# A change to a kernel

A Trainium2 kernel in raw Bass. Each change is traced through the code before it is run; then its result is given, and at the end why.

## The inputs

From the reference program:

~~~python
D_MODEL = 1024
BATCH = 1
SEQ = 1024
DEPTH = 2
GRID_W = 64
D_ATTN = D_MODEL // 2
D_HGRN = D_MODEL // 4
D_CONV = D_MODEL - D_ATTN - D_HGRN
HEAD_DIM = 64
N_HEADS = D_ATTN // HEAD_DIM
N_KV_HEADS = 2
KV_GROUP = N_HEADS // N_KV_HEADS
ROPE_THETA = 10000.0
Q_BLOCK = 128
HGRN_HEAD_DIM = 64
HGRN_HEADS = D_HGRN // HGRN_HEAD_DIM
HGRN_CHUNK = 64
F_MIN = 1e-6
CONV_WIDTH = 31
CONV_PAD = (CONV_WIDTH - 1) // 2
D_FF = ((8 * D_MODEL // 3 + 255) // 256) * 256
EPS = 1e-6
LN_EPS = 1e-5
SPLITS = (D_ATTN, N_KV_HEADS * HEAD_DIM, N_KV_HEADS * HEAD_DIM,
          D_HGRN, D_HGRN, D_HGRN, D_HGRN, D_HGRN, D_CONV, D_CONV)
D_IN_PROJ = int(sum(SPLITS))
SPLIT_IDX = tuple(int(c) for c in np.cumsum(SPLITS)[:-1])
kernel_name = "hybrid_attn_hgrn2_conformer_encoder"
_drawn_inputs = setup_inputs
def setup_inputs(seed: int = 0) -> dict:
    key = jax.random.key(seed)
    ks = jax.random.split(key, 24)
    f32 = jnp.float32
    def gain(k, shape):
        return 1.0 + 0.02 * jax.random.normal(k, shape, f32)
    def bias(k, shape):
        return 0.02 * jax.random.normal(k, shape, f32)
    def dense(k, shape, fan_in):
        return jax.random.normal(k, shape, f32) * fan_in ** -0.5
    return {
        "x": jax.random.normal(ks[0], (BATCH, SEQ, D_MODEL), f32),
        "mix_norm_w": gain(ks[1], (DEPTH, D_MODEL)),
        "w_in": dense(ks[2], (DEPTH, D_MODEL, D_IN_PROJ), D_MODEL),
        "q_norm_w": gain(ks[3], (DEPTH, HEAD_DIM)),
        "k_norm_w": gain(ks[4], (DEPTH, HEAD_DIM)),
        "hgrn_lb_logits": 0.5 * jax.random.normal(ks[5], (DEPTH, 2, D_HGRN), f32),
        "hgrn_gnorm_w": gain(ks[6], (DEPTH, HGRN_HEAD_DIM)),
        "conv_dw_w": dense(ks[7], (DEPTH, CONV_WIDTH, D_CONV), CONV_WIDTH),
        "conv_dw_b": bias(ks[8], (DEPTH, D_CONV)),
        "conv_ln_w": gain(ks[9], (DEPTH, D_CONV)),
        "conv_ln_b": bias(ks[10], (DEPTH, D_CONV)),
        "conv_pw_w": dense(ks[11], (DEPTH, D_CONV, D_CONV), D_CONV),
        "conv_pw_b": bias(ks[12], (DEPTH, D_CONV)),
        "attn_out_norm_w": gain(ks[13], (DEPTH, D_ATTN)),
        "conv_out_norm_w": gain(ks[14], (DEPTH, D_CONV)),
        "w_out": dense(ks[15], (DEPTH, D_MODEL, D_MODEL), D_MODEL),
        "ffn_norm_w": gain(ks[16], (DEPTH, D_MODEL)),
        "w_gate": dense(ks[17], (DEPTH, D_MODEL, D_FF), D_MODEL),
        "w_up": dense(ks[18], (DEPTH, D_MODEL, D_FF), D_MODEL),
        "w_down": dense(ks[19], (DEPTH, D_FF, D_MODEL), D_FF),
    }
def setup_inputs(seed=0):
    import zlib
    import numpy as np
    out = dict(_drawn_inputs(seed))
    spreads = {}
    factors = {'q_norm_w': 4.278,
     'k_norm_w': 4.7,
     'hgrn_gnorm_w': 8.0,
     'conv_ln_w': 4.287,
     'conv_ln_b': 4.122,
     'attn_out_norm_w': 3.235,
     'conv_out_norm_w': 5.447,
     'ffn_norm_w': 3.748,
     'conv_pw_b': 4.9}
    for name, (base, spread) in spreads.items():
        noise = np.random.default_rng([zlib.crc32(name.encode()), seed]).standard_normal(out[name].shape)
        drawn = base * np.exp(spread * noise) if base else spread * noise
        out[name] = __import__('jax').numpy.asarray(drawn.astype(out[name].dtype))
    for name, factor in factors.items():
        out[name] = (out[name] * factor).astype(out[name].dtype)
    return out
~~~

## The kernel

This version passes the check below. Parts that the changes do not touch are left out, as marked.

~~~python
from contextlib import ExitStack
import numpy as np
import concourse.bass as bass
from concourse import mybir
ALU = mybir.AluOpType
ACT = mybir.ActivationFunctionType
AX = mybir.AxisListType
F32 = mybir.dt.float32
F32R = mybir.dt.float32r
U8 = mybir.dt.uint8
U32 = mybir.dt.uint32
BF16 = mybir.dt.bfloat16
P = 128
DEPTH = 2
S = 1024
D = 1024
KT = D // P
HALF = 512
HD = 64
D_ATTN, D_HGRN, D_CONV = 512, 256, 256
N_KV = 2
GRID_W = 64
ROPE_THETA = 10000.0
CONV_WIDTH = 31
PAD = CONV_WIDTH // 2
D_FF = 2816
FT = D_FF // P
# ... lines 28 to 35 stand in the diff
            6, 7, 12, 13,
            14, 15)
GROUPS = (8, 8, 6)
N_IN, N_OUT = len(IN_ORDER), D // P
JOBS = N_IN + N_OUT + sum(2 * g + N_OUT for g in GROUPS)
JOB_OUT = N_IN
JOB_FFN = JOB_OUT + N_OUT
# ... lines 43 to 51 left out
def build(nc, x_in, w8, w6, vecs, lb_in, pw_in, consts, cos_sin_in, masks_in, y):
    with ExitStack() as ctx:
        base = [16512]
        def at(name, offset, shape, dt=F32):
            return nc.alloc_sbuf_tensor_at(name, shape, dt, offset=offset)
        def sb(name, shape, dt=F32, size=4):
            off = base[0]
            n = size
            for d in shape[1:]:
                n *= d
            base[0] += (n + 31) // 32 * 32
            return at(name, off, shape, dt)
        def sem(name):
            return ctx.enter_context(nc.semaphore(name))
        X0 = base[0]
        X = sb("x_res", [P, KT, S])
        H0 = base[0]
        HH = sb("h_hi", [P, KT, S], F32R)
        HL = sb("h_lo", [P, KT, S], F32R)
        WR = sb("w_raw", [P, 2, KT, P])
        WH = sb("w_hi", [P, 2, KT, P], F32R)
        WL = sb("w_lo", [P, 2, KT, P], F32R)
        cst = sb("consts", [P, NCONST])
        vec_all = sb("vec_all", [P, DEPTH, NVEC])
# ... lines 76 to 82 stand in the diff
        lb = sb("lb", [P, 8])
        small = sb("small", [P, 16])
        negmax = sb("negmax", [P, 64])
# ... lines 86 to 92 stand in the diff
        AL = at("act_lo", A0 + 32768, [P, 8, S], F32R)
        T0 = at("tmp0", A0 + 65792, [P, S])
        T1 = at("tmp1", A0 + 65792 + 4096, [P, S])
        cos_sin = at("cos_sin", A0 + 65792, [P, 2, S])
        cos, sin = cos_sin[:, 0, :], cos_sin[:, 1, :]
# ... lines 98 to 104 stand in the diff
        SN = at("gate_k", A0 + 8448 + 16384, [P, 4, S])
        QV = at("hgrn_qv", A0 + 8448 + 32768, [P, 4, S])
        G = at("hgrn_g", A0 + 8448 + 49152, [P, 2, S])
        QKV = at("qkv", X0, [P, 6, S])
        CA = at("conv_acc", X0 + 24576, [P, 2, S])
        RQ = at("rope_rs", A0 + 8448, [P, S])
# ... lines 111 to 130 stand in the diff
        KLL = at("k_lo", off, [P, N_KV, S], F32R); off += 8192
        QS = at("q_stack", off, [P, 2, HALF], F32R); off += 4096
        assert off <= H0 + 65536 - 8192
        off = A0 + 8448
        VST = at("v_stack", off, [P, KT, N_KV, 2, HD], F32R); off += 8192
        PTH = at("pt_hi", off, [P, 2, HALF], F32R); off += 4096
        PTL = at("pt_lo", off, [P, 2, HALF], F32R); off += 4096
# ... lines 138 to 142 left out
        B01 = ctx.enter_context(nc.psum_tensor("b01", [P, 2, HALF], F32))
        B23 = ctx.enter_context(nc.psum_tensor("b23", [P, 2, HALF], F32))
        B45 = ctx.enter_context(nc.psum_tensor("b45", [P, 2, HALF], F32))
        B67 = ctx.enter_context(nc.psum_tensor("b67", [P, 2, HALF], F32))
        JP = (B01, B23)
        def flat(t):
            return t[:, :, :].rearrange("p a b -> p (a b)")
# ... lines 150 to 170 left out
        s_rsq = sem("rope_square")
        s_rst = sem("rope_stat")
        s_rrt = sem("rope_root")
        s_rn = sem("rope_normed")
        s_rr = sem("rope_rotated")
        s_rd = sem("rope_done")
        s_dw = sem("dw_step")
# ... lines 178 to 197 stand in the diff
        s_kq = sem("k_split_hi")
        s_kl2 = sem("k_split_lo")
        s_kd = sem("k_dup")
        s_vt = sem("v_transposed")
        s_vh = sem("v_hi")
        s_vl = sem("v_lo")
        s_qh = sem("q_hi")
        s_ql2 = sem("q_lo")
        s_as = sem("attn_scores")
        s_mx = sem("attn_max")
        s_ex = sem("attn_exp")
        s_ri = sem("attn_rinv")
        s_pn = sem("attn_p_pool")
        s_pm = sem("attn_p_dve")
        s_pt = sem("attn_pt")
        s_pth = sem("attn_pt_hi")
        s_ptl = sem("attn_pt_lo")
        s_pv = sem("attn_pv")
        s_ot = sem("attn_o_lo")
        s_oo = sem("attn_o_done")
        def wait_alone(eng, s, value):
# ... lines 219 to 231 stand in the diff
            sp.dma_start(X[:, :, :], x_in).then_inc(s_x, 16)
            for dst, src in ((cst[:], consts), (vec_all[:], vecs), (lbl[:], lb_in), (pw_all[:], pw_in),
                             (mask_f32[:], masks_in)):
                sp.dma_start(dst, src).then_inc(s_const, 16)
            for s in counters:
                sp.sem_inc(s, 1)
# ... lines 238 to 240 left out
            def stream(l, jobs, first_job, first_block, src):
                kt = src.shape[2] // P
                view = src.rearrange("j p (k c) -> j p k c", k=kt)
                with sp.Fori(0, jobs // 2) as j:
                    for slot in range(2):
                        blk = first_block + 2 * j + slot
# ... lines 247 to 261 left out
        def _(pool):
            pool.memset(small[:, 8:9], 0.0).then_inc(s_split, 1)
            pool.memset(small[:, 9:10], 0.0).then_inc(s_split, 1)
            def split(slot, job):
                ge(pool, s_whi, job + 1)
                pool.tensor_tensor(WL[:, slot, :, :], WR[:, slot, :, :], WH[:, slot, :, :].bitcast(F32),
                                   ALU.subtract).then_inc(s_split, 1)
            split(0, 0)
            def splits(l, first_job, jobs):
                with pool.Fori(0, jobs // 2) as j:
                    split(1, l * JOBS + first_job + 2 * j + 1)
                    split(0, l * JOBS + first_job + 2 * j + 2)
            with pool.Fori(0, DEPTH) as l:
# ... lines 275 to 293 stand in the diff
                    pool.tensor_scalar(PB[:, u % 2, 0, :], PB[:, u % 2, 0, :], rinv[:, n:n + 1], None,
                                       ALU.mult).then_inc(s_pn, 1)
                splits(l, JOB_OUT, N_OUT)
                first = JOB_FFN
                pairs = 0
                for gi, g in enumerate(GROUPS):
                    with pool.Fori(0, g) as j:
# ... lines 301 to 304 left out
                        pool.tensor_tensor(AL[:, bass.ds(j, 1), :].rearrange("p o s -> p (o s)"), T1[:, :],
                                           AH[:, bass.ds(j, 1), :].rearrange("p o s -> p (o s)").bitcast(F32),
                                           ALU.subtract).then_inc(s_al, 1)
# ... lines 308 to 311 left out
        def _(act):
            def round_hi(slot, job, count, done):
                act.wait_ge(s_raw[slot], count)
                ge(act, s_job, done)
                act.copy(WH[:, slot, :, :], WR[:, slot, :, :]).then_inc(s_whi, 1)
            round_hi(0, 0, 16, 0)
            def next_hi(par, pair, job):
                ge(act, s_job, job)
                if par == 0:
                    act.wait_ge(s_raw[1], (pair + 1) * 16)
                    act.copy(WH[:, 1, :, :], WR[:, 1, :, :]).then_inc(s_whi, 1)
                else:
                    act.wait_ge(s_raw[0], (pair + 2) * 16)
                    act.copy(WH[:, 0, :, :], WR[:, 0, :, :]).then_inc(s_whi, 1)
# ... lines 326 to 332 left out
            def norm_hi(l, n):
                ge(act, s_stat, l * 2 + n + 1)
                act.activation(RS[:, :], flat(B45), ACT.Sqrt, bias=small[:, 1:2], scale=1.0 / D).then_inc(s_root, 1)
# ... lines 336 to 357 left out
            act.activation(lbl[:, :, :], lbl[:, :, :], ACT.Exp).then_inc(s_lbe, 1)
            with act.Fori(0, DEPTH) as l:
                norm_hi(l, 0)
                act.dma_start(cos_sin[:, :, :], cos_sin_in).then_inc(s_rope, 16)
                def to_qkv(j, par, ps):
                    act.copy(QKV[:, bass.ds(2 * j + par, 1), :].rearrange("p o s -> p (o s)"), ps).then_inc(s_free[par], 1)
# ... lines 364 to 370 left out
                for t in range(5):
                    ge(act, s_rst, l * 5 + t)
                    act.activation(RQ2[:, :], QKV[:, t, :], ACT.Square).then_inc(s_rsq, 1)
                    ge(act, s_rst, l * 5 + t + 1)
                    ge(act, s_rn, l * 5 + t)
                    act.activation(RQ[:, :], flat(B45), ACT.Sqrt, bias=small[:, 2:3] if t < 4 else small[:, 1:2],
                                   scale=1.0 if t < 4 else 1.0 / HD).then_inc(s_rrt, 1)
                def gates(j, par, ps):
                    i = bass.ds(2 * j + par, 1)
                    act.activation(SF[:, i, :].rearrange("p o s -> p (o s)"), ps, ACT.Sigmoid)
                    act.activation(SN[:, i, :].rearrange("p o s -> p (o s)"), ps, ACT.Sigmoid,
                                   scale=-1.0).then_inc(s_free[par], 1)
                ge(act, s_rd, l * 5 + 5)
                job_pairs(l, 10, 4, gates, gates)
                def to_qv(j, par, ps):
                    act.copy(QV[:, bass.ds(2 * j + par, 1), :].rearrange("p o s -> p (o s)"), ps).then_inc(s_free[par], 1)
                job_pairs(l, 14, 4, to_qv, to_qv)
                def to_g(j, par, ps):
                    act.activation(G[:, par, :], ps, ACT.Silu).then_inc(s_free[par], 1)
                job_pairs(l, 18, 2, to_g, to_g)
# ... lines 391 to 420 stand in the diff
                    act.activation(NR[:, t, :], flat(ps), ACT.Sqrt, bias=small[:, 1:2],
                                   scale=1.0 / HD).then_inc(s_ta, 1)
                ge(act, s_tv, tv + 2)
                act.activation(SQT[:, 0:2, :], CA[:, :, :], ACT.Square).then_inc(s_ta, 1)
                ge(act, s_tp, tp + 4)
                act.activation(NR[:, 0, :], flat(B23), ACT.Sqrt, bias=small[:, 3:4],
                               scale=1.0 / D_CONV).then_inc(s_ta, 1)
# ... lines 428 to 431 left out
                ins.then_inc(s_ta, 1)
# ... lines 433 to 437 left out
                ins.then_inc(s_ta, 1)
                ge(act, s_tp, tp + 6)
                act.activation(NR[:, 0, :], flat(B01), ACT.Sqrt, bias=small[:, 1:2],
                               scale=1.0 / D_CONV).then_inc(s_ta, 1)
                act.drain()
                for g in range(N_KV):
                    act.copy(KHH[64 * g:64 * g + 64, g, :], QKV[64 * g:64 * g + 64, 4, :]).then_inc(s_kq, 1)
                act.drain()
                for g in range(N_KV):
                    o = 64 - 64 * g
                    act.copy(KHH[o:o + 64, g, :], KHH[64 * g:64 * g + 64, g, :].bitcast(F32)).then_inc(s_kd, 1)
                ge(act, s_kl2, l * 2 + 2)
                for g in range(N_KV):
                    o = 64 - 64 * g
                    act.copy(KLL[o:o + 64, g, :], KLL[64 * g:64 * g + 64, g, :].bitcast(F32)).then_inc(s_kd, 1)
                ge(act, s_vt, l + 1)
                act.copy(VST[:, :, :, 0, :], B67[:, :, :].rearrange("p a (b g e) -> p (a b) g e", g=N_KV, e=HD)).then_inc(s_vh, 1)
                def q_hi(u):
# ... lines 456 to 459 left out
                    act.copy(QS[r, u % 2, :], QKV[r, t, h * HALF:(h + 1) * HALF]).then_inc(s_qh, 1)
# ... lines 461 to 491 left out
                act.activation(SQT[:, :, :], QKV[:, 0:4, :], ACT.Square).then_inc(s_ta, 1)
                for n, (k, src) in enumerate(MIX):
                    if n == 4:
                        ge(act, s_tp, tp + 7)
                        act.activation(NR[:, 0, :], flat(B45), ACT.Sqrt, bias=small[:, 1:2],
                                       scale=1.0 / D_ATTN).then_inc(s_ta, 1)
# ... lines 498 to 501 left out
                    act.copy(HH[:, k, :], src).then_inc(s_mh, 1)
# ... lines 503 to 505 left out
                first, pairs = JOB_FFN, 0
                for gi, g in enumerate(GROUPS):
                    with act.Fori(0, g) as j:
# ... lines 509 to 513 left out
                        act.activation(T0[:, :], flat(B01), ACT.Silu).then_inc(s_free[0], 1)
# ... lines 515 to 517 left out
                        act.copy(AH[:, bass.ds(j, 1), :].rearrange("p o s -> p (o s)"), T1[:, :]).then_inc(s_ah, 1)
# ... lines 519 to 528 left out
        def _(dve):
            SUB, MUL, ADD = ALU.subtract, ALU.mult, ALU.add
            def mul(out, a, b):
                return dve.tensor_tensor(out, a, b, MUL)
            dve.memset(small[:, 1:2], EPS)
            dve.memset(small[:, 2:3], EPS * HD)
# ... lines 535 to 542 stand in the diff
                dve.drain()
                ge(dve, s_sq, i + 1)
                dve.tensor_tensor(ACC[:, :], ACC[:, :], SQ[:, :], ADD).then_inc(s_acc, 1)
            dve.wait_ge(s_x, 16)
            for k in range(KT):
# ... lines 548 to 558 left out
            dve.tensor_copy(small[:, 8:9], ll[:, 0, 0:1]).then_inc(s_small, 1)
# ... lines 560 to 605 left out
            with dve.Fori(0, DEPTH) as l:
# ... lines 607 to 618 left out
                def glu(j, par, ps):
                    ge(dve, s_free[0], l * (JOBS // 2) + 3 + j + 1)
                    u = U[:, bass.ds(j, 1), PAD:PAD + S].rearrange("p o s -> p (o s)")
                    dve.tensor_tensor(u, ps, u, MUL).then_inc(s_free[1], 1)
                job_pairs(l, 6, 4, None, glu)
                dve.wait_ge(s_rope, (l + 1) * 16)
                for t in range(5):
# ... lines 626 to 629 left out
                    dve.scalar_tensor_tensor(src, src, col("qn" if t < 4 else "kn"), RQ[:, :], MUL, MUL).then_inc(s_rn, 1)
# ... lines 631 to 634 left out
                    dve.tensor_tensor(src, src, RT[:, :], ADD).then_inc(s_rd, 1)
                dve.drain()
                for w in range(CONV_WIDTH):
                    for t in range(2):
# ... lines 639 to 645 left out
                        ins.then_inc(s_dw, 1)
                dve.drain()
                for par in range(2):
                    ge(dve, s_free[par], l * (JOBS // 2) + 7)
                for dt in range(4):
                    dve.tensor_scalar(SF[:, dt, :], SF[:, dt, :], lb[:, 4 + dt:5 + dt], lb[:, dt:dt + 1], MUL, ADD)
                    dve.tensor_scalar(SN[:, dt, :], SN[:, dt, :], lb[:, 4 + dt:5 + dt], None, MUL)
# ... lines 653 to 660 stand in the diff
                for dt in range(4):
                    run = SF[:, dt, :] if dt < 2 else SF[:, dt, ::-1]
# ... lines 663 to 729 stand in the diff
                dve.reciprocal(NR[:, :, :], NR[:, :, :])
                dve.drain()
                dve.scalar_tensor_tensor(HO[:, :, :], HO[:, :, :], col("hgn"), NR[:, :, :], MUL, MUL)
                dve.drain()
                mul(HO[:, :, :], HO[:, :, :], G[:, :, :]).then_inc(s_tv, 1)
                ge(dve, s_tp, tp + 3)
                for t in range(2):
                    ins = dve.scalar_tensor_tensor(CA[:, t, :], flat(B01), -1.0 / D_CONV, CA[:, t, :], MUL, ADD)
                ins.then_inc(s_tv, 1)
# ... lines 739 to 743 left out
                ins.then_inc(s_tv, 1)
# ... lines 745 to 749 left out
                ins.then_inc(s_tv, 1)
                dve.drain()
                ge(dve, s_kq, l * 2 + 2)
                for g in range(N_KV):
                    r = slice(64 * g, 64 * g + 64)
                    dve.tensor_tensor(KLL[r, g, :], QKV[r, 4, :], KHH[r, g, :].bitcast(F32), SUB).then_inc(s_kl2, 1)
                ge(dve, s_vh, l + 1)
                dve.tensor_tensor(VST[:, :, :, 1, :], B67[:, :, :].rearrange("p a (b g e) -> p (a b) g e", g=N_KV, e=HD),
                                  VST[:, :, :, 0, :].bitcast(F32), SUB).then_inc(s_vl, 1)
                def q_lo(u):
# ... lines 760 to 762 left out
                    dve.tensor_tensor(QS[o, u % 2, :], QKV[r, t, h * HALF:(h + 1) * HALF],
                                      QS[r, u % 2, :].bitcast(F32), SUB).then_inc(s_ql2, 1)
                def o_sum(u):
                    t, par, h = u // 4, (u // 2) % 2, u % 2
                    ge(dve, s_ot, l * 16 + u + 1)
                    dve.tensor_tensor(QKV[64 * par:64 * par + 64, t, h * HALF:(h + 1) * HALF],
                                      B67[0:64, u % 2, :], OT[:, :], ADD).then_inc(s_oo, 1)
                def normalise(n):
                    ge(dve, s_ex, l * 64 + n + 1)
                    dve.reciprocal(rinv[:, n:n + 1], rowsum[:, n:n + 1]).then_inc(s_ri, 1)
# ... lines 773 to 824 left out
                first, pairs = JOB_FFN, 0
# ... lines 826 to 843 left out
        def _(pe):
# ... lines 845 to 849 left out
            def jobs(l, first, count, xh, xl, order, s_k, k0, each=None):
                with pe.Fori(0, count // 2) as j:
                    for par in range(2):
# ... lines 853 to 855 left out
                        last = len(order) - 1
# ... lines 857 to 869 left out
            with pe.Fori(0, DEPTH) as l:
# ... lines 871 to 874 left out
                for t in range(6):
                    if t < 5:
# ... lines 877 to 879 left out
                        full(B45, head_ones, RQ2[:, :]).then_inc(s_rst, 1)
                    if t > 0:
                        ge(pe, s_rn, l * 5 + t)
                        ge(pe, s_rd, l * 5 + t - 1)
                        full(B67, rot, QKV[:, t - 1, :]).then_inc(s_rr, 1)
                jobs(l, 10, 4, HH, HL, order, s_hl, l * 16)
                jobs(l, 14, 4, HH, HL, order, s_hl, l * 16)
# ... lines 887 to 930 stand in the diff
                full(B67, head_ones, SQT[:, 1, :]).then_inc(s_tp, 1)
                ge(pe, s_dw, (l + 1) * 2 * CONV_WIDTH)
                full(B01, ones, CA[:, 0, :], True, False)
                full(B01, ones, CA[:, 1, :], False, True).then_inc(s_tp, 1)
                ge(pe, s_ta, ta + 4)
                full(B23, ones, SQT[:, 0, :], True, False)
                full(B23, ones, SQT[:, 1, :], False, True).then_inc(s_tp, 1)
# ... lines 938 to 941 left out
                ins.then_inc(s_tp, 1)
                ge(pe, s_ta, ta + 7)
                full(B01, ones, SQT[:, 0, :], True, False)
                full(B01, ones, SQT[:, 1, :], False, True).then_inc(s_tp, 1)
# ... lines 946 to 948 left out
                ins.then_inc(s_vt, 1)
                ge(pe, s_ta, ta + 8)
                ge(pe, s_kd, (l + 1) * 4)
                def pv(v, kt):
# ... lines 953 to 963 left out
                    ins.then_inc(s_pv, 1)
                for u in range(18):
                    v = u - 1
                    for m in range(4):
# ... lines 968 to 978 left out
                        if 0 <= v < 16:
                            for kt in (2 * m, 2 * m + 1):
# ... lines 981 to 989 left out
                                ins.then_inc(s_pt, 1)
# ... lines 991 to 999 left out
                ins.then_inc(s_tp, 1)
# ... lines 1001 to 1003 left out
                first, pairs = JOB_FFN, 0
# ... lines 1005 to 1010 left out
def _tables():
# ... lines 1012 to 1015 left out
    half = HD // 2
# ... lines 1017 to 1024 left out
                a = h * 64 + q * 32 + i
                rot[a + 16, a] = -1.0
                rot[a, a + 16] = 1.0
    ones = np.ones((P, P), f)
    heads = np.zeros((P, P), f)
    heads[:64, :64] = heads[64:, 64:] = 1.0
# ... lines 1031 to 1043 stand in the diff
    from concourse.bass_utils import run_bass_kernel_spmd
    a = {k: np.asarray(v) for k, v in inputs.items()}
    def blocks(w, cols=None, rows=KT):
        n = w.shape[1] // P
        b = w.reshape(rows, P, n, P).transpose(2, 1, 0, 3).reshape(n, P, rows * P)
        return b if cols is None else b[list(cols)]
# ... lines 1050 to 1069 left out
    consts, cos_sin, masks = _tables()
# ... lines 1071 to 1087 left out
~~~

## The check

Each version is built for the chip and then run in the instruction-level simulator with its race detector on. The run must end, and the outputs must be finite and agree with the reference within bounds. A version can fail by a data race, a semaphore race, a deadlock, NaN or inf, wrong values, a read of memory that it has not written, or a refusal by the build. The simulator fills memory that was never written with NaN and refuses most reads of bytes that still belong to an earlier tile. The race detector takes semaphore waits and drains, with what follows from them, as order. Queue order serves between TensorE's matmuls and transposes, except in the row-tile case below; on another engine it does not order a compute instruction's write after an earlier compute instruction's read, whatever the distance. It also counts as data races, when nothing orders them, two engines on one PSUM bank and 32-partition quadrant, reads included; two matmuls from different row tiles of one tiling mode into one bank and quadrant; and two Pool instructions in which different Q7 cores both read or both write the same 16 partitions, the cores being counted from each operand's start partition. A wait on an engine's compute instruction covers its earlier compute instructions. Most reads of SBUF or PSUM bytes last written under another tensor's name are refused, padding included.

## Change 1, to the kernel above

~~~diff
--- before.py
+++ after.py
@@ -28,8 +28,10 @@
 EPS, LN_EPS, F_MIN = 1e-6, 1e-5, 1e-6
 C = 128
 NC = S // C
-LEVELS = 6
-BLOCKS = (128, 64, 32, 16, 8)
+STEPS = 2 * NC
+LEAF = 8
+BLOCKS = (128, 64, 32, 16)
+Q_START, Q_LEAF, RECT, K_LEAF, K_END, V_SLOT, SLOTS = 0, 1, 2, 6, 7, 8, 9
 IN_ORDER = (0, 1, 2, 3, 4, 5,
             18, 16, 19, 17,
             8, 9, 10, 11,
@@ -76,7 +78,7 @@
         vec = sb("vec", [P, NVEC])
         pw_all = sb("pw_all", [P, DEPTH, 2 * D_CONV])
         pw = sb("pw", [P, 2, D_CONV])
-        masks = sb("masks", [P, 2, LEVELS, C], U8, 1)
+        masks = sb("masks", [P, 2, 3, C], U8, 1)
         keep = sb("keep", [P, S], BF16, 2)
         lbl = sb("lb_logits", [P, DEPTH, 4])
         lb_all = sb("lb_all", [P, DEPTH, 8])
@@ -86,7 +88,7 @@
         rowsum = sb("rowsum", [P, 64])
         rinv = sb("rinv", [P, 64])
         state = sb("state", [P, 4, P])
-        dec = sb("dec", [P, 2, 2])
+        dec = sb("dec", [P, 4, 2])
         rot, ones, head_ones, ident = (cst[:, i * P:(i + 1) * P] for i in range(4))
         A0 = base[0]
         AH = at("act_hi", A0, [P, 8, S], F32R)
@@ -98,7 +100,7 @@
         SQ, ACC = T0, T1
         RS = at("rs", A0, [P, S])
         HT = at("h_tmp", A0 + 4096, [P, 3, S])
-        mask_f32 = at("mask_f32", A0, [P, 2, LEVELS, C])
+        mask_f32 = at("mask_f32", A0, [P, 2, 3, C])
         UW = 1056
         U = at("conv_u", A0, [P, 2, UW])
         SF = at("gate_b", A0 + 8448, [P, 4, S])
@@ -111,20 +113,13 @@
         RT = at("rope_t", A0 + 8448 + 4096, [P, S])
         RQ2 = at("rope_sq", A0 + 8448 + 8192, [P, S])
         off = H0
-        EX, QL, KL, KIN, QB, TOK, MS = [], [], [], [], [], [], []
-        for d in range(2):
-            EX.append(at(f"ex{d}", off, [P, 2, 7, C])); off += 7168
-            QL.append(at(f"ql{d}", off, [P, 2, LEVELS, C])); off += 6144
-            KL.append(at(f"kl{d}", off, [P, 2, LEVELS, C])); off += 6144
-            KIN.append(at(f"kin{d}", off, [P, 4, C])); off += 2048
-            QB.append(at(f"qb{d}", off, [P, 2, C])); off += 1024
-            TOK.append(at(f"tok{d}", off, [P, 4, C])); off += 2048
-            MS.append(at(f"ms{d}", off, [P, 4, C])); off += 2048
-        E2 = []
-        for d in range(2):
-            E2.append(at(f"e2{d}", off, [P, 2, 2, C])); off += 2048
-        HO = at("hgrn_o", off, [P, 2, S]); off += 8192
-        assert off <= H0 + 65536
+        EX, TOK, MS = [], [], []
+        for b in range(4):
+            EX.append(at(f"ex{b}", off, [P, SLOTS, 2, C])); off += SLOTS * 1024
+            TOK.append(at(f"tok{b}", off, [P, 2, 2, C])); off += 2048
+            MS.append(at(f"ms{b}", off, [P, 2, 2, C])); off += 2048
+        off = H0 + 65536 - 8192
+        HO = at("hgrn_o", off, [P, 2, S])
         off = H0
         PB = at("probs", off, [P, 2, 4, S]); off += 32768
         KHH = at("k_hi", off, [P, N_KV, S], F32R); off += 8192
@@ -178,20 +173,21 @@
         s_gf = sem("gate_f")
         s_gl = sem("gate_log")
         s_gb = sem("gate_sum")
-        s_d = [sem("diff_fw"), sem("diff_bw")]
-        s_e = [sem("exp_fw"), sem("exp_bw")]
-        s_ql = [sem("ql_fw"), sem("ql_bw")]
-        s_kl = [sem("kl_fw"), sem("kl_bw")]
-        s_tr = [sem("tr_fw"), sem("tr_bw")]
-        s_tok = [sem("tok_fw"), sem("tok_bw")]
+        s_hd = sem("hgrn_diff")
+        s_pd = sem("hgrn_diff_pool")
+        s_he = sem("hgrn_exp")
+        s_qm = sem("hgrn_q_mul")
+        s_km = sem("hgrn_k_mul")
+        s_tr = sem("hgrn_transposed")
+        s_tok = sem("hgrn_tok")
         s_sc = sem("hgrn_scores")
-        s_cp = sem("hgrn_scores_taken")
-        s_ho = [sem("ho_fw"), sem("ho_bw")]
-        s_hof = [sem("ho_taken_fw"), sem("ho_taken_bw")]
+        s_rc = sem("hgrn_halves_copied")
+        s_cp = sem("hgrn_masked_copied")
+        s_ho = sem("hgrn_out")
+        s_st = sem("hgrn_state")
         s_ta = sem("tail_act")
         s_tv = sem("tail_dve")
         s_tp = sem("tail_pe")
-        s_kv = [sem("kv_fw"), sem("kv_bw")]
         s_mf = sem("mix_attn_f32")
         s_mh = sem("mix_hi")
         s_ml = sem("mix_lo")
@@ -219,13 +215,22 @@
             eng.wait_ge(s, value)
             eng.sem_inc(s_passed, 1)
         counters = [s_whi, s_job, *s_free, s_acc, s_sq, s_stat, s_root, s_ht, s_hh, s_hl, s_ah, s_al, s_small, s_lbe,
-                    s_rsq, s_rst, s_rrt, s_rn, s_rr, s_rd, s_dw, s_gf, s_gl, s_gb, *s_d, *s_e, *s_ql, *s_kl, *s_tr,
-                    *s_tok, s_sc, *s_ho, *s_hof, s_ta, s_tv, s_tp, *s_kv, s_mf, s_mh, s_ml, s_kq, s_kl2, s_kd, s_vt,
-                    s_vh, s_vl, s_qh, s_ql2, s_as, s_mx, s_ex, s_ri, s_pn, s_pm, s_pt, s_pth, s_ptl, s_pv, s_ot, s_oo]
+                    s_rsq, s_rst, s_rrt, s_rn, s_rr, s_rd, s_dw, s_gf, s_gl, s_gb, s_hd, s_pd, s_he, s_qm, s_km, s_tr,
+                    s_tok, s_sc, s_rc, s_cp, s_ho, s_st, s_ta, s_tv, s_tp, s_mf, s_mh, s_ml, s_kq, s_kl2, s_kd,
+                    s_vt, s_vh, s_vl, s_qh, s_ql2, s_as, s_mx, s_ex, s_ri, s_pn, s_pm, s_pt, s_pth, s_ptl, s_pv, s_ot,
+                    s_oo]
         def ge(eng, s, count):
             eng.wait_ge(s, count + 1)
         def ge_alone(eng, s, count):
             wait_alone(eng, s, count + 1)
+        def tokens(j, b):
+            n, d = 2 * j + b // 2, b % 2
+            start = n * C if d == 0 else S - C - n * C
+            return start, start + C - 1 if d == 0 else start
+        def halves(ap, size, d, later):
+            v = ap.rearrange("p t (n q) -> p t n q", q=size)
+            upper = later == (d == 0)
+            return v[:, :, :, size // 2:] if upper else v[:, :, :, :size // 2]
         block = ctx.enter_context(nc.Block())
         @block.sync
         def _(sp):
@@ -275,19 +280,45 @@
                 splits(l, 0, N_IN)
                 ge(pool, s_gb, l + 1)
                 ge_alone(pool, s_job, l * JOBS + N_IN)
-                with pool.Fori(0, NC) as i:
-                    for d in range(2):
-                        n = l * NC + i
-                        tok = bass.ds(i * C, C) if d == 0 else bass.ds(S - C - i * C, C)
-                        ge(pool, s_ho[d], n)
-                        ge_alone(pool, s_e[d], n + 1)
-                        for t in range(2):
-                            pool.tensor_tensor(KL[d][:, t, :, :], EX[d][:, t, 1:7, :],
-                                               SN[:, 2 * d + t, tok].unsqueeze(1).to_broadcast([P, LEVELS, C]),
-                                               ALU.mult)
-                        pool.tensor_tensor(KIN[d][:, 0:2, :], E2[d][:, 0, :, :], SN[:, 2 * d:2 * d + 2, tok], ALU.mult)
-                        pool.tensor_tensor(QB[d][:, :, :], E2[d][:, 1, :, :], QV[:, 0:2, tok], ALU.mult)
-                        pool.tensor_copy(KIN[d][:, 2:4, :], QV[:, 2:4, tok]).then_inc(s_kl[d], 1)
+                def exponents(j, b):
+                    start, last = tokens(j, b)
+                    d = b % 2
+                    f = SF[:, 2 * d:2 * d + 2, bass.ds(start, C)]
+                    blocks = f.rearrange("p t (n q) -> p t n q", q=LEAF)
+                    mid = LEAF // 2 - 1 + d
+                    pool.tensor_tensor(EX[b][:, K_LEAF, :, :].rearrange("p t (n q) -> p t n q", q=LEAF),
+                                       blocks[:, :, :, mid:mid + 1].to_broadcast([P, 2, C // LEAF, LEAF]), blocks,
+                                       ALU.subtract)
+                    pool.tensor_tensor(EX[b][:, K_END, :, :],
+                                       SF[:, 2 * d:2 * d + 2, bass.ds(last, 1)].to_broadcast([P, 2, C]), f,
+                                       ALU.subtract).then_inc(s_pd, 1)
+                def keys(j, b):
+                    start, _ = tokens(j, b)
+                    d, tok = b % 2, bass.ds(start, C)
+                    k = SN[:, 2 * d:2 * d + 2, tok]
+                    ge_alone(pool, s_he, l * STEPS + 4 * j + b + 1)
+                    pool.tensor_copy(EX[b][:, V_SLOT, :, :], QV[:, 2:4, tok])
+                    pool.tensor_tensor(EX[b][:, K_LEAF:K_END + 1, :, :], EX[b][:, K_LEAF:K_END + 1, :, :],
+                                       k.unsqueeze(1).to_broadcast([P, 2, 2, C]), ALU.mult)
+                    for z, size in enumerate(BLOCKS):
+                        part = halves(EX[b][:, RECT + z, :, :], size, d, False)
+                        ins = pool.tensor_tensor(part, part, halves(k, size, d, False), ALU.mult)
+                    ins.then_inc(s_km, 1)
+                for b in range(3):
+                    exponents(0, b)
+                keys(0, 0)
+                keys(0, 1)
+                def step(j, b, ahead):
+                    if b + 3 < ahead:
+                        ge_alone(pool, s_ho, l * STEPS + 4 * j + b)
+                        exponents(j + (b + 3) // 4, (b + 3) % 4)
+                    if b + 2 < ahead:
+                        keys(j + (b + 2) // 4, (b + 2) % 4)
+                with pool.Fori(0, STEPS // 4 - 1) as j:
+                    for b in range(4):
+                        step(j, b, 8)
+                for b in range(4):
+                    step(STEPS // 4 - 1, b, 4)
                 for u in range(16):
                     n = u * 4
                     ge_alone(pool, s_ri, l * 64 + n + 1)
@@ -391,30 +422,39 @@
                 act.drain()
                 ge(act, s_gf, l + 1)
                 act.activation(SF[:, :, :], SF[:, :, :], ACT.Ln).then_inc(s_gl, 1)
-                with act.Fori(0, NC) as i:
-                    for d in range(2):
-                        n = l * NC + i
-                        start = i * C if d == 0 else S - C - i * C
-                        tok = bass.ds(start, C)
-                        last = bass.ds(start + C - 1 if d == 0 else start, 1)
-                        ge(act, s_d[d], n + 1)
-                        ge(act, s_hof[d], n)
-                        act.activation(EX[d][:, :, 6, :], EX[d][:, :, 0, :], ACT.Exp)
-                        act.activation(EX[d][:, :, 1:6, :], EX[d][:, :, 1:6, :], ACT.Exp, scale=-1.0)
-                        act.activation(E2[d][:, 0, :, :], E2[d][:, 0, :, :], ACT.Exp, scale=-1.0)
-                        act.activation(E2[d][:, 1, :, :], SF[:, 2 * d:2 * d + 2, tok], ACT.Exp)
-                        act.activation(dec[:, d, :].unsqueeze(2), SF[:, 2 * d:2 * d + 2, last], ACT.Exp)
-                        act.drain()
-                        act.activation(EX[d][:, :, 0, :], EX[d][:, :, 0, :], ACT.Exp, scale=-1.0).then_inc(s_e[d], 1)
-                    for d in range(2):
-                        n = l * NC + i
-                        ge(act, s_tr[d], n + 1)
-                        ge(act, s_ho[d], n)
-                        act.copy(flat(TOK[d]), B67[:, d, :]).then_inc(s_tok[d], 1)
+                def decays(j, b):
+                    start, last = tokens(j, b)
+                    d, k = b % 2, l * STEPS + 4 * j + b
+                    ge(act, s_hd, k + 1)
+                    ge(act, s_pd, k + 1)
+                    act.activation(EX[b][:, Q_LEAF:K_END + 1, :, :], EX[b][:, Q_LEAF:K_END + 1, :, :], ACT.Exp)
+                    act.activation(dec[:, b, :].unsqueeze(2), SF[:, 2 * d:2 * d + 2, bass.ds(last, 1)], ACT.Exp)
+                    act.activation(EX[b][:, Q_START, :, :], SF[:, 2 * d:2 * d + 2, bass.ds(start, C)],
+                                   ACT.Exp).then_inc(s_he, 1)
+                for b in range(3):
+                    decays(0, b)
+                def step(j, b, ahead):
+                    d, k = b % 2, l * STEPS + 4 * j + b
+                    ge(act, s_tr, k + 1)
+                    act.copy(TOK[b][:, :, :, :].rearrange("p a t c -> p (a t c)"), B67[:, 1, :]).then_inc(s_tok, 1)
+                    ge(act, s_sc, 3 * k + 1)
+                    for z, size in ((0, 128), (1, 64)):
+                        for first in range(0, C, size):
+                            lo, hi = slice(first, first + size // 2), slice(first + size // 2, first + size)
+                            r, c = (lo, hi) if d == 0 else (hi, lo)
+                            ins = act.copy(MS[b][r, :, :, c], B01[r, :, 2 * z * C:2 * (z + 1) * C].rearrange(
+                                "p a (t c) -> p a t c", t=2)[:, :, :, c])
+                    ins.then_inc(s_rc, 1)
+                    if b + 3 < ahead:
+                        decays(j + (b + 3) // 4, (b + 3) % 4)
+                with act.Fori(0, STEPS // 4 - 1) as j:
+                    for b in range(4):
+                        step(j, b, 8)
+                for b in range(4):
+                    step(STEPS // 4 - 1, b, 4)
                 act.drain()
                 ta, tv, tp = l * 10, l * 4, l * 7
-                ge(act, s_hof[0], (l + 1) * NC)
-                ge(act, s_hof[1], (l + 1) * NC)
+                ge(act, s_st, (l + 1) * STEPS)
                 act.activation(SQT[:, 0:2, :], HO[:, :, :], ACT.Square).then_inc(s_ta, 1)
                 for t, ps in ((0, B45), (1, B67)):
                     ge(act, s_tp, tp + 1 + t)
@@ -535,8 +575,6 @@
             dve.memset(small[:, 3:4], LN_EPS)
             dve.memset(small[:, 4:5], 0.0)
             dve.memset(ACC[:, :], 0.0)
-            dve.memset(small[:, 5:6], 0.0).then_inc(s_cp, 1)
-            dve.memset(small[:, 6:7], 0.0).then_inc(s_cp, 1)
             dve.drain()
             dve.memset(small[:, 7:8], 0.0).then_inc(s_small, 1)
             def add_square(i):
@@ -653,8 +691,8 @@
                 dve.drain()
                 dve.tensor_scalar(SF[:, :, :], SF[:, :, :], F_MIN, None, ALU.max).then_inc(s_gf, 1)
                 ge(dve, s_job, l * JOBS + N_IN)
-                for d in range(2):
-                    dve.memset(MS[d][:, :, :], 0.0)
+                for b in range(4):
+                    dve.memset(MS[b][:, :, :, :], 0.0)
                 dve.memset(HO[:, :, :], 0.0)
                 dve.memset(state[:, :, :], 0.0)
                 ge(dve, s_gl, l + 1)
@@ -663,67 +701,72 @@
                     ins = dve.tensor_tensor_scan(run, keep[:, :], run, 0.0, MUL, ADD)
                 dve.drain()
                 dve.memset(small[:, 7:8], 0.0).then_inc(s_gb, 1)
-                with dve.Fori(0, NC) as i:
-                    n = l * NC + i
-                    for d in range(2):
-                        start = i * C if d == 0 else S - C - i * C
-                        tok = bass.ds(start, C)
-                        b = SF[:, 2 * d:2 * d + 2, tok]
-                        ge_alone(dve, s_kl[d], n)
-                        nb = C // 4
-                        bb = b.rearrange("p t (n q) -> p t n q", q=4)
-                        ref = bb[:, :, :, 1 + d:2 + d].to_broadcast([P, 2, nb, 4])
-                        dve.tensor_tensor(EX[d][:, :, 0, :].rearrange("p t (n q) -> p t n q", q=4), ref, bb, SUB)
-                        for lev, size in enumerate(BLOCKS):
-                            nb = C // size
-                            bb = b.rearrange("p t (n q) -> p t n q", q=size)
-                            at_ref = size // 2 - 1 + d
-                            ref = bb[:, :, :, at_ref:at_ref + 1].to_broadcast([P, 2, nb, size])
-                            dve.tensor_tensor(EX[d][:, :, 1 + lev, :].rearrange("p t (n q) -> p t n q", q=size),
-                                              bb, ref, SUB)
-                        last = bass.ds(start + C - 1 if d == 0 else start, 1)
-                        dve.tensor_tensor(E2[d][:, 0, :, :], b, SF[:, 2 * d:2 * d + 2, last].to_broadcast([P, 2, C]), SUB)
-                        dve.drain()
-                        bits = EX[d][:, :, 1:6, :].bitcast(U32)
-                        dve.tensor_scalar(bits, bits, 0x7FFFFFFF, None, ALU.bitwise_and).then_inc(s_d[d], 1)
-                    for d in range(2):
-                        start = i * C if d == 0 else S - C - i * C
-                        tok = bass.ds(start, C)
-                        ge(dve, s_e[d], n + 1)
-                        for t in range(2):
-                            ins = mul(QL[d][:, t, :, :], EX[d][:, t, 0:6, :],
-                                      QV[:, t, tok].unsqueeze(1).to_broadcast([P, LEVELS, C]))
-                        ins.then_inc(s_ql[d], 1)
-                    for d in range(2):
-                        ge(dve, s_ho[d], n)
-                        for half in range(2):
-                            blk = n * 4 + 2 * d + half
-                            for c in range(6):
-                                z, t = c // 2, c % 2
-                                if z == 0:
-                                    ge(dve, s_sc, blk * 2 + t + 1)
-                                wait_alone(dve, s_cp, blk * 6 + c + 1)
-                                dve.copy_predicated(
-                                    MS[d][:, 2 * t:2 * t + 2, :],
-                                    masks[:, d, 3 * half + z, :].unsqueeze(1).to_broadcast([P, 2, C]),
-                                    JP[t][:, :, z * C:(z + 1) * C]).then_inc(s_cp, 1)
-                    for d in range(2):
-                        start = i * C if d == 0 else S - C - i * C
-                        tok = bass.ds(start, C)
-                        ge(dve, s_ho[d], n + 1)
-                        ps = B45[:, d, 0:2 * C].rearrange("p (t c) -> p t c", t=2)
-                        dve.tensor_tensor(HO[:, :, tok], ps, HO[:, :, tok], ADD)
-                        for p in range(2):
-                            r, c = slice(64 * p, 64 * p + 64), slice(64 * p, 64 * p + 64)
-                            mul(state[r, 2 * d:2 * d + 2, c], state[r, 2 * d:2 * d + 2, c],
-                                dec[r, d, :].unsqueeze(2).to_broadcast([64, 2, 64]))
-                        dve.drain()
-                        for p in range(2):
-                            r, c = slice(64 * p, 64 * p + 64), slice(64 * p, 64 * p + 64)
-                            kv = B67[r, d, 0:2 * P].rearrange("p (t c) -> p t c", t=2)[:, :, c]
-                            ins = dve.tensor_tensor(state[r, 2 * d:2 * d + 2, c], kv, state[r, 2 * d:2 * d + 2, c], ADD)
-                        dve.drain()
-                        dve.memset(small[:, 7:8], 0.0).then_inc(s_hof[d], 1)
+                def exponents(j, b):
+                    start, _ = tokens(j, b)
+                    d = b % 2
+                    f = SF[:, 2 * d:2 * d + 2, bass.ds(start, C)]
+                    blocks = f.rearrange("p t (n q) -> p t n q", q=LEAF)
+                    mid = LEAF // 2 - 1 + d
+                    dve.tensor_tensor(EX[b][:, Q_LEAF, :, :].rearrange("p t (n q) -> p t n q", q=LEAF), blocks,
+                                      blocks[:, :, :, mid:mid + 1].to_broadcast([P, 2, C // LEAF, LEAF]), SUB)
+                    for z, size in enumerate(BLOCKS):
+                        mid, nb = size // 2 - 1 + d, C // size
+                        ref = f.rearrange("p t (n q) -> p t n q", q=size)[:, :, :, mid:mid + 1]
+                        ref = ref.to_broadcast([P, 2, nb, size // 2])
+                        for later in (True, False):
+                            out, part = halves(EX[b][:, RECT + z, :, :], size, d, later), halves(f, size, d, later)
+                            one, two = (part, ref) if later else (ref, part)
+                            ins = dve.tensor_tensor(out, one, two, SUB)
+                    ins.then_inc(s_hd, 1)
+                def queries(j, b):
+                    start, _ = tokens(j, b)
+                    d = b % 2
+                    q = QV[:, 0:2, bass.ds(start, C)]
+                    ge(dve, s_he, l * STEPS + 4 * j + b + 1)
+                    mul(EX[b][:, Q_START:Q_LEAF + 1, :, :], EX[b][:, Q_START:Q_LEAF + 1, :, :],
+                        q.unsqueeze(1).to_broadcast([P, 2, 2, C]))
+                    for z, size in enumerate(BLOCKS):
+                        part = halves(EX[b][:, RECT + z, :, :], size, d, True)
+                        ins = mul(part, part, halves(q, size, d, True))
+                    ins.then_inc(s_qm, 1)
+                for b in range(3):
+                    exponents(0, b)
+                queries(0, 0)
+                queries(0, 1)
+                def step(j, b, ahead):
+                    d, k = b % 2, l * STEPS + 4 * j + b
+                    ge(dve, s_rc, k + 1)
+                    for n, (ps, m, part) in enumerate(((B23, 1, 0), (B23, 2, 1), (B45, 0, 0))):
+                        if n != 1:
+                            ge(dve, s_sc, 3 * k + 2 + n // 2)
+                        ge_alone(dve, s_cp, 3 * k + n)
+                        dve.copy_predicated(
+                            MS[b][:, :, :, :], masks[:, d, m, :].unsqueeze(1).unsqueeze(1).to_broadcast([P, 2, 2, C]),
+                            ps[:, :, 2 * part * C:2 * (part + 1) * C].rearrange("p a (t c) -> p a t c", t=2)).then_inc(s_cp, 1)
+                    if b + 3 < ahead:
+                        ge_alone(dve, s_ho, k)
+                        exponents(j + (b + 3) // 4, (b + 3) % 4)
+                    for p in range(2):
+                        r = slice(64 * p, 64 * p + 64)
+                        mul(state[r, 2 * d:2 * d + 2, r], state[r, 2 * d:2 * d + 2, r],
+                            dec[r, b, :].unsqueeze(2).to_broadcast([64, 2, 64]))
+                    tok = bass.ds(tokens(j, b)[0], C)
+                    dve.drain()
+                    ge_alone(dve, s_ho, k + 1)
+                    dve.tensor_tensor(HO[:, :, tok], B67[:, 0, 0:2 * C].rearrange("p (t c) -> p t c", t=2),
+                                      HO[:, :, tok], ADD)
+                    for p in range(2):
+                        r = slice(64 * p, 64 * p + 64)
+                        kv = B67[r, 0, 2 * C:].rearrange("p (t c) -> p t c", t=2)[:, :, r]
+                        ins = dve.tensor_tensor(state[r, 2 * d:2 * d + 2, r], kv, state[r, 2 * d:2 * d + 2, r], ADD)
+                    ins.then_inc(s_st, 1)
+                    if b + 2 < ahead:
+                        queries(j + (b + 2) // 4, (b + 2) % 4)
+                with dve.Fori(0, STEPS // 4 - 1) as j:
+                    for b in range(4):
+                        step(j, b, 8)
+                for b in range(4):
+                    step(STEPS // 4 - 1, b, 4)
                 dve.drain()
                 ta, tv, tp = l * 10, l * 4, l * 7
                 ge(dve, s_ta, ta + 3)
@@ -887,44 +930,54 @@
                 jobs(l, 18, 2, HH, HL, order, s_hl, l * 16)
                 for par in range(2):
                     ge_alone(pe, s_free[par], l * (JOBS // 2) + N_IN // 2)
-                with pe.Fori(0, NC) as i:
-                    n = l * NC + i
-                    for d in range(2):
-                        ge(pe, s_kl[d], n + 1)
-                        ge(pe, s_hof[d], n)
-                        for z in range(4):
-                            ins = pe.transpose(B67[:, d, z * C:(z + 1) * C], KIN[d][:, z, :], ident)
-                        ins.then_inc(s_tr[d], 1)
-                    for d in range(2):
-                        ge(pe, s_ql[d], n + 1)
-                        for half in range(2):
-                            for t in range(2):
-                                blk = n * 4 + 2 * d + half
-                                pe.wait_ge(s_cp, blk * 6 + t + 1)
-                                for p in range(2):
-                                    r = slice(64 * p, 64 * p + 64)
-                                    for z in range(3):
-                                        lev = 3 * half + z
-                                        kslot = 5 if lev == 0 else lev - 1
-                                        ins = pe.matmul(JP[t][:, p, z * C:(z + 1) * C], KL[d][r, t, kslot, :],
-                                                        QL[d][r, t, lev, :], start=True, stop=True)
-                                ins.then_inc(s_sc, 1)
-                    for d in range(2):
-                        ge(pe, s_tok[d], n + 1)
-                        for t in range(2):
-                            pe.matmul(B67[:, d, t * P:(t + 1) * P], TOK[d][:, t, :], TOK[d][:, 2 + t, :],
-                                      start=True, stop=True)
-                        for t in range(2):
-                            out = B45[:, d, t * C:(t + 1) * C]
-                            pe.matmul(out, state[:, 2 * d + t, :], QB[d][:, t, :], start=True, stop=False,
-                                      skip_group_check=True)
-                            if t == 0:
-                                pe.wait_ge(s_cp, (n * 2 + d + 1) * 12 + 2)
-                            for p in range(2):
-                                r = slice(64 * p, 64 * p + 64)
-                                ins = pe.matmul(out[r, :], TOK[d][:, 2 + t, r], MS[d][:, 2 * t + p, :],
-                                                start=False, stop=True, skip_group_check=True)
-                        ins.then_inc(s_ho[d], 1)
+                def scores(ps, part, b, key_slot, query_slot):
+                    for t in range(2):
+                        for p in range(2):
+                            r = slice(64 * p, 64 * p + 64)
+                            c = (2 * part + t) * C
+                            ins = pe.matmul(ps[:, p, c:c + C], EX[b][r, key_slot, t, :], EX[b][r, query_slot, t, :],
+                                            start=True, stop=True)
+                    return ins
+                def begin(j, b):
+                    k = l * STEPS + 4 * j + b
+                    ge(pe, s_km, k + 1)
+                    ge(pe, s_tok, k)
+                    for z in range(4):
+                        ins = pe.transpose(B67[:, 1, z * C:(z + 1) * C], EX[b][:, K_END + z // 2, z % 2, :], ident)
+                    ins.then_inc(s_tr, 1)
+                    ge(pe, s_qm, k + 1)
+                    ge(pe, s_rc, k)
+                    scores(B01, 0, b, RECT, RECT)
+                    scores(B01, 1, b, RECT + 1, RECT + 1).then_inc(s_sc, 1)
+                begin(0, 0)
+                def step(j, b, ahead):
+                    d, k = b % 2, l * STEPS + 4 * j + b
+                    ge(pe, s_cp, 3 * k)
+                    scores(B23, 0, b, RECT + 2, RECT + 2)
+                    scores(B23, 1, b, RECT + 3, RECT + 3).then_inc(s_sc, 1)
+                    scores(B45, 0, b, K_LEAF, Q_LEAF).then_inc(s_sc, 1)
+                    ge(pe, s_tok, k + 1)
+                    ge(pe, s_st, k)
+                    for t in range(2):
+                        pe.matmul(B67[:, 0, (2 + t) * C:(3 + t) * C], TOK[b][:, 0, t, :], TOK[b][:, 1, t, :],
+                                  start=True, stop=True)
+                    for t in range(2):
+                        pe.matmul(B67[:, 0, t * C:(t + 1) * C], state[:, 2 * d + t, :], EX[b][:, Q_START, t, :],
+                                  start=True, stop=False, skip_group_check=True)
+                    if b + 1 < ahead:
+                        begin(j + (b + 1) // 4, (b + 1) % 4)
+                    ge(pe, s_cp, 3 * k + 3)
+                    for t in range(2):
+                        for p in range(2):
+                            r = slice(64 * p, 64 * p + 64)
+                            ins = pe.matmul(B67[r, 0, t * C:(t + 1) * C], TOK[b][:, 1, t, r], MS[b][:, p, t, :],
+                                            start=False, stop=True, skip_group_check=True)
+                    ins.then_inc(s_ho, 1)
+                with pe.Fori(0, STEPS // 4 - 1) as j:
+                    for b in range(4):
+                        step(j, b, 8)
+                for b in range(4):
+                    step(STEPS // 4 - 1, b, 4)
                 ta, tv, tp = l * 10, l * 4, l * 7
                 ge(pe, s_ta, ta + 1)
                 full(B45, head_ones, SQT[:, 0, :]).then_inc(s_tp, 1)
@@ -1031,13 +1084,13 @@
     consts = np.concatenate([rot, ones, heads, np.eye(P, dtype=f)], axis=1)
     cos_sin = np.stack([np.cos(ang), np.sin(ang)], axis=1).astype(f)
     s, t = np.meshgrid(np.arange(C), np.arange(C), indexing="ij")
-    masks = np.zeros((P, 2, LEVELS, C), f)
+    masks = np.zeros((P, 2, 3, C), f)
     for d in range(2):
         first, later = (s, t) if d == 0 else (t, s)
-        masks[:, d, 0] = (s // 4 == t // 4) & (first <= later)
-        for lev, size in enumerate(BLOCKS):
+        masks[:, d, 0] = (s // LEAF == t // LEAF) & (first <= later)
+        for n, size in ((1, 32), (2, 16)):
             same = s // size == t // size
-            masks[:, d, 1 + lev] = same & (first % size < size // 2) & (later % size >= size // 2)
+            masks[:, d, n] = same & (first % size < size // 2) & (later % size >= size // 2)
     return consts, cos_sin, masks
 def kernel(**inputs):
     import concourse.bacc as bacc
~~~

### Trace

1. Hunks in order.
- Constants: `LEVELS` goes; `STEPS = 16`, `LEAF = 8`, four `BLOCKS`, nine slots in `EX`.
- `masks` and `mask_f32` shrink to `[P, 2, 3, C]`; `dec` grows to `[P, 4, 2]`.
- Four buffers `EX[b]`, `TOK[b]`, `MS[b]` replace the per-direction ones; `HO` sits at `H0 + 57344`.
- Semaphores: `s_hd, s_pd, s_he, s_qm, s_km, s_tr, s_tok, s_sc, s_rc, s_cp, s_ho, s_st`, all in `counters`.
- Pool: `exponents`, `keys`. ACT: `decays`, token copy, half copies. DVE: the `s_cp` memsets go; new exponents, queries, masked copies, state update. PE: `begin`, `step`. `_tables`: three masks.

2. Space. Per b: 9216 + 2048 + 2048 = 13312 bytes; four give 53248, below 57344 where `HO` starts. `EX` is `[P, 9, 2, 128]` F32 = 9216 bytes. `HH` and `HL` hold 65536 from `H0`. It fits, with 4096 spare. `PB` and `k_hi` overlay from `H0` later, as before.

3. Counter bases. `sp.sem_inc(s, 1)` starts each listed counter at 1, and `ge` waits for count + 1. Formerly `s_cp` was outside the list and took two memset increments; it is now listed, and those memsets to `small[:, 5:6]` and `6:7` go. Is either column read elsewhere? Printed reads are 1, 2, 3 and 8; the rest is left out. Each counter has one incrementing engine: `s_pd`, `s_km` Pool; `s_he`, `s_tok`, `s_rc` ACT; `s_hd`, `s_qm`, `s_cp`, `s_st` DVE; `s_tr`, `s_sc`, `s_ho` PE.

4. Counts per layer: 16 each, `s_sc` and `s_cp` 48. PE uses `3 * k` for `s_cp` with k = l*16 + step, matching three increments per step. `s_sc`: begin(k) gives 3k+1, then 3k+2 and 3k+3. Is PE's order consistent? Step k issues two, then begin(k+1) gives 3(k+1)+1. ACT waits 3k+1, DVE 3k+2 (n=0) and 3k+3 (n=2: 2 + 2//2). These match.

5. Deadlock, k = 0. DVE issues exponents 0..2 and queries 0, 1 after `s_he` 1, 2. Pool issues exponents 0..2, then keys 0, 1. ACT issues decays 0..2. PE begin(0): `s_km` 1, transposes, `s_qm` 1, B01 scores. Step 0: `s_cp` 0, B23, B45, `s_tok` 1, `s_st` 0, kv, state part, begin(1), `s_cp` 3, last product, `s_ho` 1. begin(1) needs `s_km` 2, `s_tok` 1, `s_qm` 2, `s_rc` 1: ACT gives `s_rc` after sc 1, and nothing there depends on PE going further. DVE step 0 waits `s_rc` 1, copies, then `s_ho` 0, exponents(3), the `mul` on `state`, `s_ho` 1, the additions, `s_st` 1, queries(2) on `s_he` 3. ACT step 0 then decays(3) on `s_hd` 4, `s_pd` 4. Pool step 0: `s_ho` 0, exponents(3), keys(2).

6. Middle, k = 5. DVE before its `s_ho` 6 wait has issued exponents(8), waiting only `s_ho` 5. PE begin(6) needs `s_qm` 7, given in DVE's step 4 (queries 6), `s_km` 7 from Pool step 4, `s_tok` 6 and `s_rc` 6. Queries(6) need `s_he` 7, i.e. decays(6) from ACT step 3. The chain runs backwards in k only. At the last step, `ahead` = 4 cuts b+3, b+2, b+1 to j = 3; in the loop `ahead` = 8 always passes, up to j+1 = 3. No cycle.

7. Does reuse of `EX[b]` hold? exponents(k+3) write buffer (k+3)%4, last used by step k-1. The wait is `s_ho` ≥ k, meaning step k-1 complete, which covers every PE read of it. ACT reads of `EX[k-1]` finished before `s_he` k. DVE's own mul on `EX[k-1]`: `s_qm` → PE → `s_ho`. Pool's own: `s_km` → PE. The DVE exponent and Pool slots differ (1, 2..5 against 6, 7); `V_SLOT` is written in keys after `s_he`, well after `s_ho`. Closed for both engines.

8. ACT `decays` in place. It reads slots 1..7 after `s_hd` and `s_pd`, writes `Q_START` (slot 0) from SF. Was slot 0's old PE read finished? `s_hd` k+1 implies DVE passed `s_ho`. `dec[:, b]`: old read by DVE in step k-1 for that b, while decays(k+3) waits `s_hd` for exponents(k+3), issued on DVE after step k-1's `s_st`. A wait on a compute instruction covers its engine's earlier compute instructions. Closed. DVE reads `dec[b]` at step k after queries(k) waited `s_he`.

9. Do `keys` and `queries` touch disjoint halves? `halves(..., later)`: later for d = 0 is upper, for d = 1 lower; Pool takes the other. Both after `s_he`. Slots 6–7 Pool, 0–1 DVE. Disjoint bytes in RECT. The Pool-to-Pool path: `keys(b)` multiplies `K_LEAF`..`K_END` written by Pool exponents, then ACT; ordered through `s_he`. The Q7 race concerns different cores on the same 16 partitions; every operand starts at partition 0.

10. Are exponents safe? RECT for later part − ref, ref − earlier. SF is a running sum of logs. For d = 0, the later query half carries f(t) − f(mid), mid = size/2 − 1, at most 0; the key half f(mid) − f(s), at most 0. For d = 1 mid = size/2, the first row of the upper half, and the scan runs reversed, so f there sums from the end; later (lower) f(t) − f(mid) ≤ 0. Chunk reset is by `keep`, unchanged with C = 128. Leaf: `Q_LEAF` f − mid, `K_LEAF` mid − f, at mid 3 or 4 of 8. The largest one-sided span is 4 positive logs, each at least ln 1e-6 = −13.8: 55.3, exp = 1e24, times k and q finite. Unwanted leaf products off the diagonal: q up to e^55.3 and k up to e^55.3 give 1e48 before small factors, beyond 3.4e38. Would inf arise in the scores? Q_LEAF grows only if f at positions before mid is 55 above; this needs gates near F_MIN in four consecutive tokens. The drawn gates (standard inputs) make such logs far smaller; typically logs of a few units. Sums near 15 to 20 per side stay finite.

11. PSUM banks. `B01` [p, 1024 as 2 banks]: `scores` writes `ps[:, p, c:c+C]`, c = (2·part+t)·C up to 512: bank p. Row groups p = 0 and 1 (K rows 0–63, 64–127) go to banks 0 and 1, separate, so two row tiles avoid one bank. Same p pieces share the row tile. Transposes go to `B67[:, 1]`, full rows. The final product: `B67[r, 0, ...]`, full-K with column tiles; different quadrants.

12. Bank conflicts. B67[:,1]: PE begin(k+1) transposes wait `s_tok` k+1, so ACT's copy of k is done. B01: begin(k+1) waits `s_rc` k+1. B23 and B45: step k waits `s_cp` 3k, DVE done with the previous. B67[:,0]: PE waits `s_st` k, DVE reads after `s_ho` k+1, and PE's next write there waits `s_st` k+1. In step k B23 finishes before DVE (3k+2); PE then writes B45, other banks. DVE n = 1 reads B23 under the same wait. Layer start: B01 and B23 last read under `s_free`; B45 and B67 earlier uses sit before jobs, covered by the order through rope. Transpose fp32 and start matmuls.

13. Accumulation groups in B67[:,0]. kv uses start at columns 256..511; state part start=True for t = 0 then t = 1 in the same bank, then start=False over both. Per the Trainium skill on PSUM, a `first_mm` clears the bits of the whole bank on its quadrants. So t = 1's start clears the bits of t = 0's columns, and t = 0's later start=False product would overwrite, dropping the state term. Formerly t = 0's start and its accumulating matmuls were issued before t = 1's start, so the group closed first. The change moves both starts ahead of both accumulations: `for t in range(2): pe.matmul(... start=True, stop=False ...)`, then `begin`, then `start=False`. In between, `begin` touches B67[:,1] and B01, other banks. So for t = 0 columns 0..127 bits are clear when `start=False` arrives; the first write overwrites state·Q. For k ≥ 2 the state is non-zero, so heads in t = 0 lose the carried term.

14. Does p matter? p = 0 writes quadrants 0–1, p = 1 quadrants 2–3; each finds bits cleared. t = 1 keeps its bits. So HO[:, 0, :] lacks inter-chunk contribution from the second chunk on. Is it large enough? Lower-bounded gates decay over tokens, but early tokens of each chunk carry it at the leading order of the output; group norm then scales by `hgn` ×8. The error is substantial in those channels.

15. `MS` and races briefly. ACT's half copies write `MS[b]` (r, c) blocks; DVE's masked copies follow `s_rc` and skip those by masks. ACT's `MS` write for k+4 waits `s_sc` 3(k+4)+1, issued on PE after step k's last product. DVE initial memsets of `MS` and `state` precede `s_gb`; ACT's MS writes follow `s_sc` ← `s_qm`, covering them. State: PE's reads finish before `s_ho` k+1, but `mul(state...)` on DVE stands before `ge_alone(dve, s_ho, k + 1)`. Does something order PE's read of `state[:, 2d+t]` before that mul? DVE has waited `s_sc` 3k+3 and `s_ho` k only; the state matmuls come after the B45 scores in PE order and wait for `s_tok` k+1. Nothing makes DVE wait for them: the mul rewrites `state` while PE step k may still read it.

16. Closer: the `s_rc` wait covers ACT's token copy; `s_cp`, `s_ho` k are earlier. So `mul(state...)` against `pe.matmul(..., state[:, 2 * d + t, :], ...)` of the same step is unordered on every schedule. PE also waits only `s_st` k, the previous step. This meets the detector at step 0, before any output comparison; the values would also be wrong from step 13.

17. Weighing: two faults. The unordered decay of `state` is a definite race and is met in the first step, while the run still goes; the overwritten t = 0 state term shows only when outputs are compared. The forecast is a data race on `state`, with wrong values as the second possibility.

Verdict before the run: it fails with a data race (chance of passing: 3 in 100).

### Result

The version failed with a data race.

~~~text
RaceCondition: Single-core race (core 0)
WRITE(state_69) without proper synchronization with prior op READ(state_69) which is PE instruction #1009, but this WRITE is only synchronized with PE instructions through #1006.
Prior Instruction I-6579 :  PE Matmult out=[dt.float32@b67_set:[[1024, 128], [1, 128]]] in=[dt.float32@ex0_89_set:[[2304, 128], [1, 128]], dt.float32@state_69_set:[[512, 128], [1, 128]]] start_tensor_calc=True stop_tensor_calc=False tile_size=(128, 128) tile_position=(0, 0) 
Current Instruction I-3704 : DVE TensorTensor out=[dt.float32@state_69_set:[[512, 64], [128, 2], [1, 64]]] in=[dt.float32@state_69_set:[[512, 64], [128, 2], [1, 64]], dt.float32@dec_70_set:[[8, 64], [1, 2], [0, 64]]] op=AluOpType.mult 
~~~

## Trying a fix

Step 15 found it: DVE I-3704 decays `state_69` although DVE is synchronized only through PE #1006, while PE #1009 reads it. The decay must follow the `s_ho` k + 1 wait. Step 13's separate fault is also mended: each `t` must accumulate before the next start.

~~~diff
--- before.py
+++ after.py
@@ -747,4 +747,5 @@
                         ge_alone(dve, s_ho, k)
                         exponents(j + (b + 3) // 4, (b + 3) % 4)
+                    ge_alone(dve, s_ho, k + 1)
                     for p in range(2):
                         r = slice(64 * p, 64 * p + 64)
@@ -753,5 +754,4 @@
                     tok = bass.ds(tokens(j, b)[0], C)
                     dve.drain()
-                    ge_alone(dve, s_ho, k + 1)
                     dve.tensor_tensor(HO[:, :, tok], B67[:, 0, 0:2 * C].rearrange("p (t c) -> p t c", t=2),
                                       HO[:, :, tok], ADD)
@@ -962,11 +962,10 @@
                         pe.matmul(B67[:, 0, (2 + t) * C:(3 + t) * C], TOK[b][:, 0, t, :], TOK[b][:, 1, t, :],
                                   start=True, stop=True)
-                    for t in range(2):
-                        pe.matmul(B67[:, 0, t * C:(t + 1) * C], state[:, 2 * d + t, :], EX[b][:, Q_START, t, :],
-                                  start=True, stop=False, skip_group_check=True)
                     if b + 1 < ahead:
                         begin(j + (b + 1) // 4, (b + 1) % 4)
                     ge(pe, s_cp, 3 * k + 3)
                     for t in range(2):
+                        pe.matmul(B67[:, 0, t * C:(t + 1) * C], state[:, 2 * d + t, :], EX[b][:, Q_START, t, :],
+                                  start=True, stop=False, skip_group_check=True)
                         for p in range(2):
                             r = slice(64 * p, 64 * p + 64)
~~~

The `s_ho` increment sits on the step's last matmul, so its wait covers both reads of `state`; the drain still separates decay from addition. Each `t` now finishes its sum before the next start clears the bank's bits. No count or wait value changes, and DVE already needed that `s_ho`, so no new cycle appears. The remaining risk is a later fault, in the left-out tail or in the values, that the early race hid. Chance of passing: 85 in 100.

The patched version passed the check.

The pass confirms that this version is free of the reported race; it was not run on a chip. Moving `mul(state...)` behind `ge_alone(dve, s_ho, k + 1)` cures it, giving up the decay's overlap with PE's step. No run tested the PE hunk alone. It also holds the state products until `s_cp`; `start=t == 0` at their old place would by the skill's PSUM page keep them early.

## Why change 1 failed

A write needs a semaphore order after another engine's earlier read; the check's race rules ask for it, and a drain on DVE orders nothing on PE. Before the change, the scaling of `state` followed `ge(dve, s_ho[d], n + 1)`, which protected it. A chip can be harmed: the Trainium skill's architecture page calls unsynchronised access by independent engines a real hazard. Whether DVE would overtake PE was not run.

The trace in hindsight. Step 15 decided it, and step 16 confirmed the missing order.

Step 15's "`s_sc` 3k+3 and `s_ho` k only" leaves out `s_rc` k+1, an ACT semaphore that step 16 notes and that reaches no further along PE. `s_ho` k holds at every step, also where `b + 3 < ahead` fails, since DVE's step before waited for it.

Step 3 is false in counting column 8 of `small` among the printed reads: the printed lines only write it.

Step 10 is false in "q up to e^55.3". With mid 3 or 4, queries rise over three logs, 41.4; with a key's 55.3 the product is near 1e42, not 1e48. Its small logs were a guess. The passing run shows finite outputs for its inputs.

Step 13's second fault was not run; by the PSUM page it stands. The patched version lacks it: t = 0's `start=False` matmuls are issued before t = 1's start.

Step 12's layer start rested partly on left-out lines.

To carry over. When a write is moved ahead of a wait, recheck which of the other engines' accesses to the same bytes the remaining earlier waits cover; a score semaphore raised before the state matmul does not cover that matmul.
